# A change to a kernel

A Trainium2 kernel in Tile. Each change is traced through the code before it is run; then its result is given, and at the end why.

## The inputs

From the reference program:

~~~python
D_MODEL = 1024
BATCH = 1
SEQ = 256
DEPTH = 2
GRID_W = 64
CTX_LEN = 256
BLOCK = 128
WINDOW = 128
ROPE_THETA = 10000.0
A_HQ = 8
A_HKV = 2
A_HD = 64
B_H = 4
B_HD = 64
B_VD = 2 * B_HD
C_HQ = 8
C_HKV = 2
C_HD = 128
N_EXPERTS = 16
N_GROUPS = 4
EXPERTS_PER_GROUP = N_EXPERTS // N_GROUPS
TOP_K = 2
D_EXPERT = 512
N_EVEN = (DEPTH + 1) // 2
N_ODD = DEPTH // 2
ALPHA = (2 * DEPTH) ** 0.25
BETA = (8 * DEPTH) ** -0.25
LN_EPS = 1e-5
QK_EPS = 1e-6
SUBLN_EPS = 1e-5
EVEN_SPLITS = (A_HQ * A_HD, A_HKV * A_HD, A_HKV * A_HD, B_H * 2 * B_HD, B_H * 2 * B_HD, B_H * B_VD)
EVEN_IN = sum(EVEN_SPLITS)
EVEN_OUT = A_HQ * A_HD + B_H * B_VD
ODD_SPLITS = (C_HQ * C_HD, C_HKV * C_HD, C_HKV * C_HD)
ODD_IN = sum(ODD_SPLITS)
ODD_OUT = C_HQ * C_HD
DEPTH_2 = 4
N_MIXERS = 3
N_META = 16
NORM_EPS = 1e-6
FOX_HEADS = 16
FOX_HEAD_DIM = D_MODEL // FOX_HEADS
FOX_Q_BLOCK = 128
FOX_IN = 4 * D_MODEL + FOX_HEADS
GLA_HEADS = 4
GLA_DK = D_MODEL // 2 // GLA_HEADS
GLA_GATE_RANK = 16
def setup_inputs(seed=0):
    out = dict(first_inputs(seed))
    for name, value in second_inputs(seed + 1).items():
        if name != "x":
            out[name + "_2"] = value
    return out
def setup_inputs(seed=0):
    import zlib
    import numpy as np
    out = dict(_drawn_inputs(seed))
    spreads = {}
    factors = {'sink_logits': 8.0,
     'lam_k1': 8.0,
     'lam_q2': 5.041,
     'lam_k2': 6.836,
     'subln_g': 5.642,
     'q_norm_g': 8.0,
     'k_norm_g': 8.0,
     'fox_q_gain_2': 8.0,
     'fox_k_gain_2': 8.0,
     'gla_o_gain_2': 4.885,
     'gdn_o_gain_2': 7.314}
    for name, (base, spread) in spreads.items():
        noise = np.random.default_rng([zlib.crc32(name.encode()), seed]).standard_normal(out[name].shape)
        drawn = base * np.exp(spread * noise) if base else spread * noise
        out[name] = jnp.asarray(drawn.astype(out[name].dtype))
    for name, factor in factors.items():
        out[name] = (out[name] * factor).astype(out[name].dtype)
    return out
~~~

## The kernel

This version passes the check below. Parts that the changes do not touch are left out, as marked.

~~~python
import math
from collections import deque
from contextlib import ExitStack
import numpy as np
import concourse.bass as bass
import concourse.tile as tile
from concourse import mybir
F32 = mybir.dt.float32
F32R = mybir.dt.float32r
BF16 = mybir.dt.bfloat16
I32 = mybir.dt.int32
AF = mybir.ActivationFunctionType
# ... lines 13 to 298 left out
class Net:
# ... lines 300 to 462 left out
    def layer_norm(self, r, n, gs, bs, ln, dst=None, emit=None, sums=None, h2=None):
# ... lines 464 to 522 left out
        if dst is None:
            self.pipe(8, (0, scale), (0, keep))
            return
        self.pipe(8, (0, scale), (1, modulate), *emit)
# ... lines 527 to 588 left out
    def pipe(self, n, *stages, drain=None):
        for i in range(n + max(lag for lag, _ in stages)):
            if i >= n and drain is not None:
                drain(i - n)
            for lag, f in stages:
                if 0 <= i - lag < n:
                    f(i - lag)
    def even(self):
# ... lines 597 to 630 left out
        self.pipe(8, (0, mod_mm), (1, mod_rows), (2, mod_cols), (3, mod_bias), (4, mod_h),
# ... lines 632 to 681 left out
        def scores(i):
# ... lines 683 to 720 left out
        def trans(i):
# ... lines 722 to 741 left out
        def pv(i):
# ... lines 743 to 810 left out
        def drain(i):
# ... lines 812 to 815 left out
        self.pipe(len(units), (0, scores), (1, soft_a), (2, soft_e), (3, soft_b), (6, back), (5, trans), (8, fin), (7, pv), (9, posts),
                  (0, mods), drain=drain)
# ... lines 818 to 870 left out
    def to_moe(self, r, n, gs, bs, ln, h2, route):
# ... lines 872 to 898 left out
        def trans(m):
# ... lines 900 to 911 left out
        self.keep = self.layer_norm(r, n, gs, bs, ln, lambda m: h2[:, m, :], [(0, steps), (2, trans), (2, copies)], sums(), h2)
        for _ in route:
            pass
    def moe(self, l):
# ... lines 916 to 1246 left out
        self.pipe(8, (0, back), (1 - l, add))
# ... lines 1248 to 1354 left out
    def odd(self):
# ... lines 1356 to 1433 left out
        def scores(i):
# ... lines 1435 to 1449 left out
        def trans(i):
# ... lines 1451 to 1463 left out
        def pv(i):
# ... lines 1465 to 1489 left out
        def drain(i):
# ... lines 1491 to 1494 left out
        self.pipe(16, (0, scores), (1, soft_a), (2, soft_e), (3, soft_b), (5, back), (4, trans), (7, fin), (6, pv), (0, mods), drain=drain)
# ... lines 1496 to 1686 left out
    def fox(self, l, j, last):
# ... lines 1688 to 1796 left out
        self.evacuate(lambda: gates(pf))
        unit("q", qraw, self.vec(f"fox_qg{j}"), qS)
        self.proj(key, 8, T2, qk_evac("k", kraw), c0=4)
        def v_tr(m):
            p = self.ps("s")
            c = slice(m * 128, (m + 1) * 128)
            for b in range(2):
                nc.tensor.transpose(p[:, b * 128:(b + 1) * 128], vraw[:, m, b * 128:(b + 1) * 128], self.ident)
            nc.tensor.transpose(p[:48, 256:384], vraw[:, m, 224:272], self.ident)
            nc.scalar.activation(Vt[:, :, c], p[:, :256].rearrange("p (b c) -> p b c", b=2), AF.Copy, scale=0.5)
            nc.scalar.activation(Vx[0:16, c], p[0:16, 128:256], AF.Copy, scale=0.5)
            nc.scalar.activation(Vx[32:48, c], p[32:48, 256:384], AF.Copy, scale=0.5)
        def v_evac(m, ps):
            V.tensor_mul(vraw[:, m, :], ps[:, :T2], self.R)
            self.later(lambda: v_tr(m), 1)
        unit("k", kraw, self.vec(f"fox_kg{j}"), kS)
        bg, self.bg = self.bg, 3
        self.proj(key, 8, T2, v_evac, c0=8)
        self.bg = bg
        sg, R = kraw, self.R
        def g_evac(m, ps):
            g = self.t("f1", [128, 276], F32, bufs=2)[:, :T2]
            V.tensor_mul(g, ps[:, :T2], R)
            nc.scalar.activation(sg[:, m, :], g, AF.Tanh, scale=0.5)
        W1, W2 = (t.rearrange("p m t -> p (m t)") for t in (qraw, vraw))
        PT = [W1[:, 400 * i:400 * i + 400] for i in range(4)]
        PX = [W1[:, 1600:1856], W1[:, 1856:2112], W2[:, 1728:1984]]
        P = [W2[:, 432 * i:432 * i + 432] for i in range(4)]
        mm = {}
        def scratch():
            for i in range(4):
                nc.gpsimd.memset(PT[i][:, 0:16], 0.0)
            nc.gpsimd.memset(W1[:, 1600:2112], 0.0)
            nc.gpsimd.memset(PX[2], 0.0)
            for i in range(4):
                nc.gpsimd.memset(P[i][:, 144:160], 0.0)
        def meta_scores():
            pm = mm["p"] = self.ps("s")
            nc.tensor.matmul(pm[:16, :256], self.identb[:16, :16], self.causal[:16, None, 0:16].to_broadcast([16, 16, 16]),
                             start=True, stop=False, skip_group_check=True)
            for h in range(16):
                e, g = h % 2, h // 2
                nc.tensor.matmul(pm[:16, h * 16:(h + 1) * 16], qS[e][:, g, 0:16], kS[e][:, g, 16:32],
                                 start=False, stop=h == 15, skip_group_check=True)
        h16 = lambda a: a.rearrange("p (h k) -> p h k", h=16)
        def meta_soft():
            pm3 = h16(mm["p"][:16, :256])
            mx = self.u("mm_mx", [16, 16], F32)
            V.tensor_reduce(mx, pm3, axis=AX.X, op=OP.max)
            pe = mm["e"] = self.u("z4", [16, 16, 16], F32)
            V.tensor_tensor(pe, pm3, mx[:, :, None].to_broadcast([16, 16, 16]), op=OP.subtract)
            nc.scalar.activation(pe, pe, AF.Exp)
        def meta_norm():
            pe = mm["e"]
            sm = self.u("mm_s", [16, 16], F32)
            V.tensor_reduce(sm, pe, axis=AX.X, op=OP.add)
            V.reciprocal(sm, sm)
            V.tensor_mul(pe, pe, sm[:, :, None].to_broadcast([16, 16, 16]))
        def meta_trans():
            pt = self.ps("t")
            for h in range(16):
                nc.tensor.transpose(pt[:16, h * 16:(h + 1) * 16], mm["e"][:, h, :], self.ident[:16, :16])
            mm["t"] = self.u("z1", [16, 256], F32)
            nc.scalar.activation(mm["t"], pt[:16, :256], AF.Copy)
        self.after_group.append(scratch)
        if not lo:
            self.after_group.append(meta_scores)
        self.proj(key, 2, T2, g_evac, c0=12)
        self.flush()
        hh, hl = self.hh, self.hl
        yh, yl = (self.u(nm, [128, 8, T2], F32R) for nm in ("yh", "yl"))
        def gates_left():
            for m in range(2, 8):
                wh, wl = (w.rearrange("p (k c) -> p k c", k=8) for w in self.ws.next((key, 12 + m // 2), m % 2))
                p = self.ps("mm")
                for k in (0, 4):
                    self.group(p, wh[:, k:k + 4], wl[:, k:k + 4], hh, hl, 4, T2, k0=k, start=k == 0, stop=k == 4)
                    if k == 0:
                        yield
                self.step()
# ... lines 1877 to 1882 stand in the diff
            p = ps[h] = self.ps("mm")
            for i, (q0, k0, c0, n) in enumerate(blocks):
                nc.tensor.matmul(p[:, c0:c0 + n], qS[h % 2][:, h // 2, q0:q0 + 128], kS[h % 2][:, h // 2, k0:k0 + n],
                                 start=True, stop=False)
                w = 112 if i else 128
                nc.tensor.matmul(p[:, c0 + n - w:c0 + n], self.identb, self.causal[:, :w], start=False, stop=i == 0)
            nc.tensor.matmul(p[:, 160:176], self.identb, self.causal[:, 112:], start=False, stop=True)
        def soft(h):
            p = ps.pop(h)
            s = st[h] = self.u("st", [128, 6], F32, bufs=4)
            for i, (_, _, c0, n) in enumerate(blocks):
                V.tensor_reduce(s[:, i:i + 1], p[:, c0:c0 + n], axis=AX.X, op=OP.max, negate=True)
            for i, (_, _, c0, n) in enumerate(blocks):
                nc.scalar.activation(P[h % 4][:, c0:c0 + n], p[:, c0:c0 + n], AF.Exp, bias=s[:, i:i + 1],
                                     accum_out=s[:, 2 + i:3 + i])
        def norm(h):
            s = st.pop(h)
            V.reciprocal(s[:, 4:6], s[:, 2:4])
            for i, (_, _, c0, n) in enumerate(blocks):
                (nc.gpsimd if i else V).tensor_scalar(P[h % 4][:, c0:c0 + n], P[h % 4][:, c0:c0 + n], s[:, 4 + i:5 + i],
                                                      None, op0=OP.mult)
        def trans(h):
            p = P[h % 4]
            pt = self.ps("t")
            for i, c0 in enumerate((0, 176, 304)):
                nc.tensor.transpose(pt[:, i * 128:(i + 1) * 128], p[:, c0:c0 + 128], self.ident)
            px = self.ps("o")
            nc.tensor.transpose(px[:64, 0:128], p[:, 128:192], self.ident)
            nc.scalar.activation(PT[h % 4][:, 16:400], pt[:, :384], AF.Copy)
            for i in range(2):
                r = slice(32 * i, 32 * i + 32)
                V.tensor_copy(PX[h % 3][r, i * 128:(i + 1) * 128], px[r, 0:128])
            if not lo:
                nc.gpsimd.tensor_copy(PT[h % 4][0:16, 0:16], mm["t"][:, h * 16:(h + 1) * 16])
        def pv(h):
            if h % 2 == 0:
                return
            m = h // 2
            o = self.ps("s")
            for t, b, c0, c1, d0 in ((Vt[:, 0], PT, lo, 272, lo), (Vt[:, 1], PT, 144, 272, 272), (Vx, PX, 16, 272, 0)):
                for e in range(2):
# ... lines 1924 to 1929 stand in the diff
            nc.scalar.activation(yh[:, m, :n], y[:, :n], AF.Copy)
            V.tensor_sub(yl[:, m, :n], y[:, :n], yh[:, m, :n])
        first, rest = self.mixer_out(f"foxout{j}", yh, yl, l, lo, 2)
        meta = [] if lo else [meta_soft, meta_norm, meta_trans]
# ... lines 1934 to 1944 stand in the diff
        p += self.split_chunks("gla_in", "glain", 2048)
        return p + self.split_chunks("gla_out", "glaout", 2048)
    def gla(self, l):
        nc = self.nc
        V = nc.vector
        chunks = ((0, 128), (128, 128), (256, 16))
        IG = 1.0 / 16.0
        h4 = lambda a: a.rearrange("p (h t) -> p h t", h=4)
        mk = self.u("gmk", [128, 4, 128], mybir.dt.uint8)
        mf = self.B(shape=(128, 8, 128))
        nc.scalar.dma_start(mf.rearrange("p m c -> p (m c)"), self.a["gla_masks"])
        al = self.u("walpha", [16, 512], F32)
        nc.scalar.dma_start(al, self.a["gla_alpha"])
        self.later(lambda: nc.gpsimd.tensor_copy(mk, mf[:, 0:4, :]), 3)
        pa = self.small_proj("glaa", 16, T2)
        ar = self.u("z4", [16, T2], F32)
        Ball = self.B()
        bT, zz = Ball[:, 0:4, :], Ball[:, 4:8, :]
        e = self.B()[:, 0:4, :]
        ba = self.vec("gla_ba")
        def gate_rows():
            V.tensor_mul(ar, pa[:16, :T2], self.R[:16])
            self.later(lambda: gates(0), 1)
            self.later(lambda: gates(2), 2)
            self.later(logs, 3)
            self.later(sums, 4)
        def gates(h0):
            for h in range(h0, h0 + 2):
                p = self.ps("t")
                nc.tensor.matmul(p[:, :T2], al[:, h * 128:(h + 1) * 128], ar, start=True, stop=True)
                V.tensor_scalar(zz[:, h, :], p[:, :T2], ba[:, h:h + 1], None, op0=OP.add)
        def logs():
            V.scalar_tensor_tensor(e, zz, -1.0, zz, op0=OP.mult, op1=OP.min)
            nc.scalar.activation(e, e, AF.Exp)
            nc.scalar.activation(e, e, AF.Ln, bias=1.0)
        def sums():
            V.scalar_tensor_tensor(zz, zz, 0.0, e, op0=OP.min, op1=OP.subtract)
            for h in range(4):
                for s, w in chunks:
                    V.tensor_tensor_scan(bT[:, h, s:s + w], self.ones[:, 0:1].to_broadcast([128, w]),
                                         zz[:, h, s:s + w], 0.0, op0=OP.mult, op1=OP.add)
        self.evacuate(gate_rows)
        qk = self.B()
        q, k = qk[:, 0:4, :], qk[:, 4:8, :]
        def qk_evac(m, ps):
            if m < 4:
                V.scalar_tensor_tensor(qk[:, m, :], ps[:, :T2], 128 ** -0.5, self.R, op0=OP.mult, op1=OP.mult)
            else:
                V.tensor_mul(qk[:, m, :], ps[:, :T2], self.R)
            if m == 5:
                self.later(lambda: decays(1), 1)
            if m == 7:
                self.later(lambda: products(0, k, q), 1)
        Ab = self.B().rearrange("p m t -> p (m t)")
        A0 = Ab[:, :4 * T2].rearrange("p (h t) -> p h t", h=4)
        A1 = Ab[:, 4 * T2:4 * (T2 + 144)].rearrange("p (h t) -> p h t", h=4)
        A2 = self.u("A2", [16, 4, 16], F32)
        dec, big = {}, {}
        def parts(t, lev):
            L = 1 << (lev - 1)
            if lev <= 4:
                v = t.rearrange("p h t -> p (h t)").rearrange("p (b l) -> p b l", l=2 * L)
                return v[:, :, 0:L], v[:, :, L:], v[:, :, L - 1:L].to_broadcast([128, 4 * T2 // (2 * L), L])
            v = t[:, :, 0:256].rearrange("p h (b l) -> p h b l", l=2 * L)
            return v[:, :, :, 0:L], v[:, :, :, L:], v[:, :, :, L - 1:L].to_broadcast([128, 4, 128 // L, L])
        def decays(lev):
            W = dec[lev] = self.u("glw", [128, 4, T2], F32, bufs=2)
            b0, b1, ref = parts(bT, lev)
            w0, w1, _ = parts(W, lev)
            nc.gpsimd.tensor_tensor(w0, ref, b0, op=OP.subtract)
            nc.gpsimd.tensor_tensor(w1, b1, ref, op=OP.subtract)
            n = T2 if lev <= 4 else 256
            nc.scalar.activation(W[:, :, :n], W[:, :, :n], AF.Exp, scale=IG)
            self.later(lambda: operands(lev), 2)
        def operands(lev):
            W = dec.pop(lev)
            M = self.u("glm", [128, 4, T2], F32, bufs=3)
            (w0, w1, _), (m0, m1, _), (k0, _, _), (_, q1, _) = (parts(t, lev) for t in (W, M, k, q))
            V.tensor_tensor(m0, k0, w0, op=OP.mult)
            V.tensor_tensor(m1, q1, w1, op=OP.mult)
# ... lines 2025 to 2027 left out
        def products(lev, M, Q=None):
# ... lines 2029 to 2049 left out
            if lev <= 4:
# ... lines 2051 to 2053 left out
                pv = h4(p[:16, :64])
                if lev == 0:
                    V.tensor_tensor(A2, pv, self.ident[:16, None, :16].to_broadcast([16, 4, 16]), op=OP.mult)
                else:
                    V.copy_predicated(A2, mk[:16, lev % 4:lev % 4 + 1, :16].to_broadcast([16, 4, 16]), pv)
# ... lines 2059 to 2076 left out
        def cross(K, Q):
            for g in range(2):
# ... lines 2079 to 2083 left out
                pv = p[:, :320].rearrange("p (h t) -> p h t", h=2)
                hh = slice(2 * g, 2 * g + 2)
                nc.scalar.activation(A0[:, hh, 128:], pv[:, :, 0:144], AF.Copy)
                nc.scalar.activation(A1[:, hh, 128:], pv[:, :, 144:], AF.Copy)
# ... lines 2088 to 2122 left out
        pv, o, sq, ss, rn = {}, {}, {}, {}, {}
        def outputs(m):
            h, c = m // 2, slice(m * 128, (m + 1) * 128)
            p = pv[m] = self.ps("mm")
# ... lines 2127 to 2129 left out
        def gate(m):
            p = pv.pop(m)
# ... lines 2132 to 2144 left out
        def norm(m):
# ... lines 2146 to 2152 left out
        self.pipe(8, (0, outputs), (1, gate), (2, squares), (2, factor), (3, norm), drain=lambda i: next(first))
# ... lines 2154 to 2159 left out
    def gdn(self, l):
# ... lines 2161 to 2404 left out
        def scores(g, tag="t"):
# ... lines 2406 to 2608 left out
        def norm(g):
# ... lines 2610 to 2637 left out
        def inverses():
# ... lines 2639 to 2654 left out
            add(norm, "m")
# ... lines 2656 to 2704 left out
        for f, *a in ((expo, 0, 1), (expo, 1, 1), A(3, 5), A(4, 5), (scores, 0, "mm"), C(3, 5), (scores, 1, "mm"),
                      C(4, 5), (gate, "m"), (expo, 2, 1), A(3, 6), (keys, 0, "mm"), A(4, 6), (expo, 3, 1), C(3, 6), (keys, 1, "mm"), C(4, 6),
                      (decay_q, 0), A(3, 7), (solve, 0), (decay_q, 1), A(4, 7), C(3, 7), (solve, 1), C(4, 7),
                      (new_values, 0), (scores, 2), (new_values, 1), (scores, 3), (keys, 2), (outputs, 0), (keys, 3),
                      (outputs, 1), (squares, 0), (decay_q, 2), (solve, 2), (squares, 1), (decay_q, 3), (norm, 0),
                      (solve, 3), (new_values, 2), (norm, 1), (gate, 0), (new_values, 3), (outputs, 2, "s"), (squares, 2), (gate, 1), (outputs, 3, "s"),
                      (squares, 3), (norm, 2), (norm, 3), (gate, 2), (gate, 3)):
# ... lines 2712 to 2770 left out
~~~

## The check

Each version is built for the chip and then run in the instruction-level simulator with its race detector on. The run must end, and the outputs must be finite and agree with the reference within bounds. A version can fail by a data race, a semaphore race, a deadlock, NaN or inf, wrong values, a read of memory that it has not written, or a refusal by the build. The simulator fills memory that was never written with NaN and refuses most reads of bytes that still belong to an earlier tile. Tile gives a tile its slot at its first write; tiles of one tag take their slots in the order in which the code first writes them, while other ready work may be reordered; a deadlock over slots is found when the kernel is built.

## Change 1, to the kernel above

~~~diff
--- before.py
+++ after.py
@@ -1877,6 +1877,7 @@
                 g_evac(m, p)
                 yield
         left = gates_left()
+        vs = {}
         blocks = ((16, 16, 0, 144), (144, 0, 160, 272))
         ps, st, pts = {}, {}, {}
         def scores(h):
@@ -1924,6 +1925,12 @@
                     nc.tensor.matmul(o[half[e], c0:c1], t[:, m * 128 + 64 * e:m * 128 + 64 * e + 64],
                                      b[(h - 1 + e) % len(b)][:, d0:d0 + c1 - c0], start=b is PT and d0 == lo, stop=b is PX,
                                      skip_group_check=True)
+            vs[m] = o
+        def take(h):
+            if h % 2 == 0:
+                return
+            m = h // 2
+            o = vs.pop(m)
             y = self.t("f4", [128, 276], F32, bufs=2)[:, :T2]
             n = T2 - lo
             V.scalar_tensor_tensor(y[:, :n], sg[:, m, lo:], 1.0, o[:, lo:T2], op0=OP.add, op1=OP.mult)
@@ -1934,11 +1941,11 @@
         def beside(h):
             if h < len(meta):
                 meta[h]()
-            for i in range(1 if h < 12 else (0, 0, 1, 1, 2, 2, 0, 0, 0)[h - 12]):
-                if h == 17 and i == 1:
+            for i in range(1 if h < 12 else (0, 0, 0, 1, 1, 2, 2, 0, 0, 0)[h - 12]):
+                if h == 18 and i == 1:
                     self.warm(self.ps("o"), 6)
                 next(left if h < 12 else first)
-        self.pipe(16, (4, trans), (0, scores), (1, soft), (2, norm), (5, pv), (0, beside), drain=lambda i: beside(16 + i))
+        self.pipe(16, (4, trans), (0, scores), (1, soft), (2, norm), (6, take), (5, pv), (0, beside), drain=lambda i: beside(16 + i))
         rest()
     def plan_gla(self, l):
         p = [(("glaa", 0), self.a["gla_a"], 128, "split", 1024)]
~~~

### Trace

**Step 1. The diff in order.**
- Hunk 1 adds `vs = {}` beside `left`, a Python dict with no storage on the chip.
- Hunk 2 ends `pv` with `vs[m] = o`. It moves the tail (tile `y` under tag "f4", the gating `scalar_tensor_tensor`, the `yh` copy, the `yl` subtract) into `take(h)`. This touches PSUM tag "s", tag "f4", `sg`, `yh` and `yl`.
- Hunk 3 makes the `beside` tuple ten long with one more leading zero, and moves the `warm` test from `h == 17` to `h == 18` (PSUM tag "o").
- Hunk 3 also adds `(6, take)` to the pipe, listed before `(5, pv)`.

**Step 2. Trip count and tuple bounds.** `pipe` runs `range(n + max(lag))`. The maximum lag was 5, giving i = 0..20, and is now 6, giving i = 0..21. While i < 16, `beside` is a lag 0 stage. From i = 16 on, `drain(i - n)` calls `beside(16 + i - 16)`, so `beside` sees h = 0..21. Does the index overrun? It is `[h - 12]`, at most 21 - 12 = 9, and `(0, 0, 0, 1, 1, 2, 2, 0, 0, 0)` has indices 0..9. The bound is met exactly.

**Step 3. Generator counts.** `left` is advanced once for each h = 0..11, twelve times. `gates_left` loops m = 2..7 with a yield at k == 0 and another after `g_evac`, which is also twelve. For `first`, the old tuple summed to 1+1+2+2 = 6 at h = 14, 15, 16, 17. The new one sums to 6 at h = 15, 16, 17, 18. The same number of advances reaches `mixer_out`'s generator, so no StopIteration and no missing step arises. The `warm` condition `h == 18 and i == 1` selects index 6, value 2, so it still fires before the last advance.

**Step 4. `take` by hand.** `pv(h)` runs at i = h + 5 and `take(h)` at i = h + 6.
- First pair: pv(1) at i = 6 sets vs[0]; take(1) at i = 7 pops it. At i = 6, take(0) returns on the even test before touching `vs`.
- Middle: pv(9) at i = 14 sets vs[4]; take(9) at i = 15 pops it.
- Last: pv(15) at i = 20 sets vs[7]; take(15) at i = 21 pops it, and 21 is a trip that the pipe makes.

Does listing `take` before `pv` make a pop precede its store? The store belongs to the preceding trip, so no. Every key is stored once and popped once.

**Step 5. Names inside `take`.** It uses `m` and `o`, both set locally, then `y`, `n`, `sg`, `lo`, `T2`, `V`, `nc`, `yh` and `yl`. `y = self.t("f4", ...)` and `n = T2 - lo` moved with the tail. The others are enclosing names that `pv` already used. `first, rest` follows the definition at the same level. The new name `vs` could only clash with left-out lines, and nothing printed uses it.

**Step 6. Lifetime of the "s" bank.** `o = self.ps("s")` is now held from the matmuls at i = 2m + 6 to the read `o[:, lo:T2]` at i = 2m + 7. Could two of these tiles be needed at once? On the odd trip 2m + 7, `pv` receives h = 2m + 2 and returns. The next `ps("s")` from `pv` comes at i = 2m + 8, after `take` has been written. Thus one `o` is open at a time even if a single slot were free to this loop. The meta tile `mm["p"]` in "s" is last read by `meta_soft` in `beside(0)`, six trips before the first `pv`.

**Step 7. Could an "s" tile from other code land between `pv` and `take` and deadlock?** On the printed lines between them, `trans` uses "t" and "o", `scores` uses "mm", and `gates_left` uses "mm". The tags inside `mixer_out` and `self.step` are left out. Whatever they are, of results and slots `take`'s read needs only `o`, `sg[:, m]` and a "f4" slot. It needs no result of `trans`, `scores`, `norm` or `first` from the intervening trip, and none of the printed lines between takes an "s" tile, so nothing printed closes a cycle: the next printed `ps("s")` comes after `take`, and `take` waits for earlier work.

**Step 8. PSUM ordering.** TensorE writes `o` and VectorE reads it one trip later. The Trainium skill on PSUM says that two engines on one bank and quadrant at once raise a collision. Here the read depends on the tile's matmuls, so a semaphore separates them, and the slot is released only after the read. VectorE still has just one PSUM input: `o` is in PSUM and `sg` is in SBUF.

**Step 9. Is `sg` ready, and does anything overwrite it?** `sg = kraw`, with `g_evac` for m = 7 run at h = 11. `take` for m = 2 is at i = 11, while its gate finished at h = 1. For m = 7 it is at i = 21, against h = 11. The scratch views `W1` and `W2` are over `qraw` and `vraw`, not `kraw`. A read one trip later sees the same bytes.

**Step 10. Does `first` reach `yh` and `yl` too early?** Columns m used to be written at i = 2m + 6 and are now written at 2m + 7. The advances of `first` moved from 14, 15, 16, 16, 17, 17 to 15, 16, 17, 17, 18, 18. Before the first advance the finished columns were m = 0..4 (m = 4 at 14) and still are (m = 4 at 15). At the last, m = 5 was done at 16 and is now done at 17. `take` precedes `beside` in a trip, including a lag 0 `beside`. On drain trips, however, the order needs a check: `if i >= n and drain is not None: drain(i - n)` stands before the stage loop.

**Step 11. The drain trips again.** For i >= 16, `beside` runs before that trip's stages. Old: at h = 16 only m = 0..4 were done, since pv(11) came later in trip 16; at h = 17, m = 0..5. New: at h = 17, take(11) comes later in trip 17, so m = 0..4; at h = 18, m = 0..5. At the advances of non-drain trips, old h = 14 and 15 saw m = 0..4 and new h = 15 sees m = 0..4. The old advance at 15 is now at 16, a drain trip, and sees m = 0..4 from take(9) at 15. Every advance sees the same finished columns as before. `rest()` comes after trip 21, when m = 7 is written.

**Step 12. The remaining buffers.** `PT`, `PX` and `P` are read by `pv` and `trans` at unchanged lags, so their modulo rotations hold. "f4" keeps bufs=2, with one `y` alive per odd trip. `warm` on "o" at 18 runs before trans(14) of that trip; before, it ran ahead of trans(13) at 17. It holds no result that a later line reads.

**Step 13. Weighing.** Nothing found breaks order, counts or bounds. The riskiest new access is `take`'s late read of `o`. On slots it is closed by `if h % 2 == 0: return` in `pv`, which leaves the odd trip without a new "s" tile, and by Step 8: the read depends on the tile's matmuls and the slot is released only after the read; the matching one-trip shift of the `first` advances is for `yh` and `yl`. The remaining doubt is the tags used inside `mixer_out`. The forecast is that the version passes.

Verdict before the run: it passes the check (chance of passing: 93 in 100).

### Result

The version passed the check.

## Why change 1 passed

A near version read memory that it had not written, or went out of bounds:

~~~text
RuntimeError: Attempt to read data for sbuf tensor yh_1418_12914 (id: 2252) accessed memory that's potentially conflicting with
  - PTm_1074_8602 (line 337, 
~~~

From that version to this one:

~~~diff
--- before.py
+++ after.py
@@ -1942,6 +1942,6 @@
             if h < len(meta):
                 meta[h]()
-            for i in range(1 if h < 12 else (0, 0, 1, 1, 2, 2, 0, 0, 0, 0)[h - 12]):
-                if h == 17 and i == 1:
+            for i in range(1 if h < 12 else (0, 0, 0, 1, 1, 2, 2, 0, 0, 0)[h - 12]):
+                if h == 18 and i == 1:
                     self.warm(self.ps("o"), 6)
                 next(left if h < 12 else first)
~~~

It could most easily have broken where `next(first)` meets `yh`. `take` writes column m of `yh` and `yl` in trip 2m + 7; before the change `pv` wrote it in trip 2m + 6. The line that keeps this right is `(0, 0, 0, 1, 1, 2, 2, 0, 0, 0)[h - 12]`: the six advances of `first` fall at h = 15, 16, 17, 17, 18, 18. Up to trip 15 `beside` stands last among the stages; from 16 the drain runs ahead of them. The columns done at those advances are 0..4 at 15, 16 and 17, and 0..5 at 18, as before the change.

The near version keeps the advances at 14, 15, 16, 16, 17, 17. At 14 `take(9)` has not run, so only columns 0..3 are done; at 17 `take(11)` comes later in the trip, so only 0..4 are. A read of `yh` issued ahead of its write in the code gets no dependency on it. The message fits this: a read of `yh_1418_12914` met bytes still held by `PTm_1074_8602`.

Which advance failed is not named: likely column 4 at 14 or column 5 at 17, since the body of `mixer_out` is left out. The deciding rule, that bytes of an earlier tile may not be read, comes from the check and the message; the column counts come from the code.

On a chip. No chip run of this version is shown, and a pass in the simulator leaves that open.

The trace in hindsight. The forecast was right. Steps 10 and 11 decided it: they paired each advance of `first` with the columns that `take` had finished, and step 11 supplied the drain order that step 10 left open. Step 13 ranked the late read of `o` as riskiest, while the near run failed on `yh`; it did name the shift of the advances. Step 7 rested on left-out tags in `mixer_out`; the pass settles that no deadlock over slots arose there in the build.

To carry over. When a stage that writes a tile is moved one pipeline trip later, recount at each advance of the consuming generator which columns are already written in code order, treating trips where the drain runs before the stages separately.
